# A change to a kernel

A Trainium2 kernel in Tile. Each change is traced through the code before it is run; then its result is given, and at the end why.

## The inputs

From the reference program:

~~~python
D_MODEL = 1024
BATCH = 1
SEQ = 512
DEPTH = 1
D_RNN = 1280
RNN_BLOCKS = 10
RNN_BW = D_RNN // RNN_BLOCKS
CONV_W = 4
LRU_C = 8.0
N_HEADS = 8
HEAD_DIM = 128
D_ATT = N_HEADS * HEAD_DIM
KV_RANK = 256
IDX_HEADS = 8
IDX_DIM = 64
TOPK_MAX = 256
Q_BLOCK = 128
IDX_SCALE = IDX_DIM ** -0.5 * IDX_HEADS ** -0.5
ATT_SCALE = HEAD_DIM ** -0.5
N_GROUPS = 4
EXP_PER_GROUP = 8
N_EXPERTS = N_GROUPS * EXP_PER_GROUP
TOP_K_INNER = 2
D_EXPERT = 512
MOE_BLOCK = 128
N_BRANCH = 2
EPS = 1e-6
SPLITS = (D_RNN, D_RNN, D_ATT, KV_RANK, IDX_HEADS * IDX_DIM, IDX_DIM, IDX_HEADS, N_BRANCH * D_MODEL)
D_IN = sum(SPLITS)
DEPTH_2 = 2
GRID_W = 64
NA_HEADS = 8
NA_HEAD_DIM = 64
NA_WIDTH = NA_HEADS * NA_HEAD_DIM
NA_WIN_ROWS = 8
NA_WIN_COLS = 16
NA_COL_BLOCK = NA_WIN_COLS
NA_KEY_COL_BLOCK = 2 * NA_WIN_COLS
DIFF_HEADS = 4
DIFF_HEAD_DIM = 64
DIFF_QK_WIDTH = DIFF_HEADS * 2 * DIFF_HEAD_DIM
DIFF_V_WIDTH = DIFF_HEADS * 2 * DIFF_HEAD_DIM
MLA_HEADS = 8
MLA_NOPE_DIM = 64
MLA_V_DIM = 64
def setup_inputs(seed=0):
    out = dict(first_inputs(seed))
    for name, value in second_inputs(seed + 1).items():
        if name != "x":
            out[name + "_2"] = value
    return out
def setup_inputs(seed=0):
    import zlib
    import numpy as np
    out = dict(_drawn_inputs(seed))
    spreads = {}
    factors = {'b_mod': 3.206,
     'norm1_g': 5.235,
     'conv_b': 6.79,
     'b_rg_a': 8.0,
     'b_rg_x': 8.0,
     'kv_norm_g': 8.0,
     'norm2_g': 7.306,
     'b_group': 7.373,
     'b_expert': 8.0,
     'final_g': 5.48,
     'b_gate_2': 8.0,
     'na_rpb_2': 8.0,
     'diff_lambda_2': 6.224,
     'diff_subln_g_2': 8.0,
     'mla_q_norm_g_2': 8.0,
     'mla_kv_norm_g_2': 8.0,
     'w_mla_qb_2': 5.013,
     'w_mla_kvb_2': 2.988}
    for name, (base, spread) in spreads.items():
        noise = np.random.default_rng([zlib.crc32(name.encode()), seed]).standard_normal(out[name].shape)
        drawn = base * np.exp(spread * noise) if base else spread * noise
        out[name] = __import__('jax').numpy.asarray(drawn.astype(out[name].dtype))
    for name, factor in factors.items():
        out[name] = (out[name] * factor).astype(out[name].dtype)
    return out
~~~

## The kernel

This version passes the check below. Parts that the changes do not touch are left out, as marked.

~~~python
import math
from contextlib import ExitStack
import numpy as np
import concourse.bass as bass
import concourse.tile as tile
from concourse import mybir
from concourse.bass import ds
F32 = mybir.dt.float32
F32R = mybir.dt.float32r
BF16 = mybir.dt.bfloat16
I32 = mybir.dt.int32
AF = mybir.ActivationFunctionType
OP = mybir.AluOpType
AX = mybir.AxisListType.X
PSUM = bass.MemoryType.PSUM
DRAM = bass.MemoryType.DRAM
# ... lines 17 to 22 left out
def constants():
# ... lines 24 to 37 left out
    for name, rot in (("rope8", 16), ("rope16", 32)):
# ... lines 39 to 41 left out
        cs = np.stack([np.cos(ang), np.sin(ang)], 0).astype(np.float32)
        c[name] = np.ascontiguousarray(cs.transpose(2, 0, 1, 3))
    m = np.zeros((128, 4, 32), np.float32)
    for n in range(4):
        ks = min(max(16 * n - 8, 0), 32)
        for q in range(128):
            qc = 16 * n + q // 8
            ws = min(max(qc - 8, 0), 48)
# ... lines 50 to 53 left out
def build(ctx, tc, I, out, dbg=None):
    nc = tc.nc
    V, S, G, PE = nc.vector, nc.scalar, nc.gpsimd, nc.tensor
    cp = ctx.enter_context(tc.tile_pool(name="cp", bufs=1))
    sb = ctx.enter_context(tc.tile_pool(name="sb", bufs=1))
    pp = ctx.enter_context(tc.tile_pool(name="pp", bufs=1, space=PSUM))
    dr = ctx.enter_context(tc.tile_pool(name="dr", bufs=1, space=DRAM))
    load = nc.sync.dma_start
    NB = dict(PG=24, PT=6, SG=5, SA=7, LO=4, RAW=3, WH=3, WL=3, SM=24)
    uid = [0]
    def t_(shape, dt, tag, name):
        uid[0] += 1
        return sb.tile(shape, dt, tag=tag, bufs=NB[tag], name=f"{name}_{uid[0]}")
    def pg(name, dt=F32R, shape=(128, 2, 512)):
        return t_(list(shape), dt, "PG", name)
    def pt_(name, dt=F32R, shape=(128, 2, 512)):
        return t_(list(shape), dt, "PT", name)
    def weave(*streams):
        live = [[g, n, 0] for g, n in streams]
# ... lines 73 to 96 left out
    def sa(name, w=512, dt=F32):
        return t_([128, w], dt, "SA", name)
    def sm(name, w, dt=F32):
        return t_([128, w], dt, "SM", name)
# ... lines 101 to 103 left out
    def trp(name):
        return mmp(name, "tr")
    def const(name, shape, dt=F32):
        return cp.tile(list(shape), dt, name=name)
    def f(ap):
        return ap.bitcast(F32)
    def split(hi, lo, src, eng=None):
        S.copy(hi, src)
        (eng or V).tensor_tensor(lo, src, f(hi), OP.subtract)
# ... lines 113 to 130 left out
    def columns(specs, tag):
        rows = t_([128, 128], F32, "SG", f"rows{tag}")
# ... lines 133 to 138 left out
        ps = trp(f"rowst{tag}")
# ... lines 140 to 254 left out
    class FM:
        def __init__(self, W, xs, base, end, eng=None):
# ... lines 257 to 285 left out
        def tile(self, c0, w=128, name="fm"):
            o = self.fetch(c0)
            ps = mmp(name)
            kt = len(self.xs)
            for (k0, g), raw in zip(self.kgs, self.raws):
                hi = t_([128, g, w], F32R, "WH", "wh")
                lo = t_([128, g, w], F32R, "WL", "wl")
                split(hi, lo, raw[:, :, o:o + w], self.eng)
                xs = self.xs[k0:k0 + g]
                mmk(ps[0:w, :], [((hi[:, k], lo[:, k]), (x[:, 0], x[:, 1])) for k, x in enumerate(xs)],
                    k0 == 0, k0 + g == kt)
            return ps
    class TM:
        def __init__(self, kt, W, c0, n, name="tm", lead=0, tail=0):
# ... lines 300 to 314 left out
        def piece(self, p, page=None):
            k0, k1, g1 = p
            raw = self.fetch(k0)
# ... lines 318 to 324 left out
        def prepare(self):
            if self.first is None:
                self.first = [self.piece(p) for p in self.pieces[:self.lead]]
            return self
        def run(self, xs, evac, nxt=None):
            n, kt = self.n, self.kt
            pss = [None] * 4
            def products(i, k, g, hi, lo):
                if pss[i] is None:
                    pss[i] = mmp(f"{self.name}{i}")
                tk = slice(i * 128, (i + 1) * 128)
# ... lines 336 to 357 left out
    def dense_tm_g(xs, W, c0, n, evac, name="tm", **k):
        yield from TM(len(xs), W, c0, n, name, **k).run(xs, evac)
    def lagging(gen, later, lag=1):
        for _ in gen:
# ... lines 362 to 366 left out
        for _ in dense_tm_g(*a, **k):
# ... lines 368 to 380 left out
    for i in range(4):
        sq = t_([128, 1024], F32, "WH", "sq")
        ms = sm("ms", 1)
        S.activation(sq, xt[i], AF.Square, accum_out=ms)
        V.tensor_scalar(ms, ms, 1.0 / 1024, 1e-6, OP.mult, OP.add)
        S.activation(xt[i], xt[i], AF.Copy, scale=rsqrt(ms, 1))
# ... lines 387 to 392 left out
    def mod_weights(j):
        raws = []
        k0 = 0
        while k0 < 8:
            big = PLAN[j][k0 // 2]
            g = 4 if big else 2
            raw = t_([128, g, 2, 256], F32, "RAW" if big else "PT", "raw")
# ... lines 400 to 405 left out
    def index_weights(j):
        raw = pg("qiw", F32)
# ... lines 408 to 420 left out
        ps = trp("modc")
# ... lines 422 to 437 left out
    def index_queries(j, raw):
# ... lines 439 to 441 left out
        for m in range(4):
            cs = slice(m * 128, m * 128 + 128)
# ... lines 444 to 464 left out
        S.activation(c, ps, AF.Copy, scale=r)
# ... lines 466 to 469 left out
    ps = fm.tile(4352, 72)
# ... lines 471 to 476 left out
    ps = trp("wit")
# ... lines 478 to 555 left out
        ps = fmx.tile(128 * b)
        y = sa("xc")
        S.activation(y, ps, AF.Identity, bias=col["conv_b"][:, b:b + 1], scale=col["conv_w"][:, 30 + b:31 + b])
# ... lines 559 to 572 left out
        S.activation(t, pr, AF.Sigmoid, bias=col["b_rg_a"][:, b:b + 1])
        S.activation(gx, pi, AF.Sigmoid, bias=col["b_rg_x"][:, b:b + 1])
        G.tensor_tensor(gx, gx, y, OP.mult)
        keep.append((b, t, gx))
    def rg_decay(keep):
# ... lines 578 to 589 left out
        ys = []
# ... lines 591 to 602 left out
        ps = fmg.tile(1280 + 128 * b)
        g2 = sg("g2")
        S.activation(g2, ps, AF.Square, scale=math.sqrt(0.044715))
        V.scalar_tensor_tensor(g2, g2, 1.0, ps, OP.add, OP.mult)
        S.activation(g2, g2, AF.Tanh, scale=math.sqrt(2.0 / math.pi))
# ... lines 608 to 612 left out
    def rg_lru():
        prev = []
        for g in range(6):
# ... lines 616 to 627 left out
            if g < 5:
                prev = rg_decay(keep)
# ... lines 630 to 645 left out
    def mod_rows(m0, m1):
        for m in range(m0, m1):
            a = pt_("macc", F32, (128, 1024))
            c0 = 2048 + m * 1024
            for k in range(8):
                raw = pg("raw", F32, (128, 1024))
# ... lines 652 to 658 left out
            for hf in range(2):
                cs = slice(hf * 512, hf * 512 + 512)
# ... lines 661 to 692 left out
    Bd = dr.tile([16, 128, 512], F32, name="Bd")
# ... lines 694 to 698 left out
    for l in range(2):
# ... lines 700 to 704 left out
        ls = const(f"ls{l}", [128, 2])
        V.tensor_reduce(ls, lp.rearrange("p (a b) -> p a b", a=2), AX, OP.add)
        exp_small(ls, ls, 2)
        nlam = const(f"nlam{l}", [128, 1])
# ... lines 709 to 711 left out
        sgc = const(f"sgc{l}", [128, 1])
# ... lines 713 to 716 left out
    def queries(h):
        ps = fmq.tile(2560 + 128 * h)
        p = pg("qT")
        split(p[:, 0], p[:, 1], ps)
        qT[h] = p
    def gate_b():
        for d in range(10, 16):
            gate(d)
            yield
    att = []
    kv = {}
    def latent_kv(g):
        raw = t_([128, 2, 2, 256], F32, "RAW", "raw")
        for n, nm in enumerate(("w_uk", "w_uv")):
            load(raw[:, n], I[nm][0].rearrange("(k p) h d -> p k (h d)", p=128)[:, :, g * 256:g * 256 + 256])
        hi = t_([128, 2, 2, 256], F32R, "WH", "wh")
        lo = t_([128, 2, 2, 256], F32R, "WL", "wl")
        split(hi, lo, raw)
        kps, vps = [], []
        for hh in range(2):
            ps = mmp("ak")
            ks = slice(hh * 128, (hh + 1) * 128)
            mmk(ps, [((hi[:, 0, k, ks], lo[:, 0, k, ks]), (cT[k][:, 0], cT[k][:, 1])) for k in range(2)], True, True)
            p = pg("kP")
            split(p[:, 0], p[:, 1], ps)
            kps.append(p)
        for u in range(2):
            ps = mmp("av")
            for m in range(2):
                tk = slice((2 * u + m) * 128, (2 * u + m + 1) * 128)
                mmk(ps[:, m * 256:(m + 1) * 256], [((cT[k][:, 0, tk], cT[k][:, 1, tk]), (hi[:, 1, k], lo[:, 1, k]))
                                                   for k in range(2)], True, True)
            p = pg("vP")
            split(p[:, 0], p[:, 1], ps)
# ... lines 751 to 753 left out
    def att_score(h, i):
# ... lines 755 to 763 left out
        ps = trp("as")
        tk = slice(i * 128, (i + 1) * 128)
        mm3(ps[:, 0:n], (q[:, 0, tk], q[:, 1, tk]), (kP[:, 0, 0:n], kP[:, 1, 0:n]), True, True)
        if i % 2 == 0:
            Pr["bm"] = t_([128, 2, 512], F32, "LO", "bm")
# ... lines 769 to 771 left out
        mx = sm("mx", 1)
        V.tensor_reduce(mx, bm, AX, OP.max)
        V.tensor_scalar(mx, mx, -1.0, -SHIFT, OP.mult, OP.add)
        su = sm("su", 1)
        S.activation(bm, bm, AF.Sigmoid, bias=mx, accum_out=su)
# ... lines 777 to 779 left out
    def att_out(h, j):
        n = 512 - 128 * j
        b = trp("apt")
        for i in range(j, 4):
            PE.transpose(b[:, (i - j) * 128:(i - j + 1) * 128], Pr[h, i][:, j * 128:(j + 1) * 128], ident)
        pt = pt_("pt")
        split(pt[:, 0, 0:n], pt[:, 1, 0:n], b[:, 0:n])
        return lambda: att_products(h, j, pt)
    def att_products(h, j, pt):
# ... lines 789 to 792 left out
        hd = slice((h % 2) * 128, (h % 2) * 128 + 128)
        mm3(po[:, j * 128:512], (vP[j][:, 0, hd], vP[j][:, 1, hd]), (pt[:, 0, 0:n], pt[:, 1, 0:n]), j == 0, j == 3)
        if j == 3:
            p = pg("att")
            split(p[:, 0], p[:, 1], po)
# ... lines 798 to 801 left out
    for d in range(8):
        ps = fmb.tile(128 * d)
# ... lines 804 to 808 left out
        G.tensor_tensor(v, v, a, OP.add)
        p = pg("mT")
        hi, lo = (p[:, n].rearrange("p (c r) -> p r c", r=8) for n in range(2))
        split(hi, lo, v.rearrange("p (r c) -> p r c", r=8))
        mT.append(p)
    def row(name, src):
        t = pg(name, F32, (128, 1024))
        load(t, src.partition_broadcast(128))
        return t
    g1R = row("g1R", mod_d[0])
    carved = [None, 1024]
    def carve(name, shape, dt=F32):
        n = int(np.prod(shape[1:]))
        if carved[1] + n > 1024:
            carved[0], carved[1] = carve_pages.pop(0), 0
        a = carved[0][:, carved[1]:carved[1] + n]
        carved[1] += n
        if len(shape) == 3:
            a = a.rearrange("p (a b) -> p a b", b=shape[2])
        elif len(shape) == 4:
            a = a.rearrange("p (a b c) -> p a b c", b=shape[2], c=shape[3])
        return a if dt == F32 else a.bitcast(dt)
# ... lines 831 to 840 stand in the diff
        h1.append(x)
    iota = carve("iota", [128, 128])
    load(iota, I["k_iota"])
    aid = const("aid", [128, 4, 2])
    load(aid, I["k_aid"])
    trif = sg("trif", 128)
    load(trif, I["k_tri"])
    tri = const("tri", [128, 128], BF16)
    V.tensor_copy(tri, trif)
    oneb = const("oneb", [128, 128], BF16)
    V.memset(oneb, 1.0)
    sh2R = row("sh2R", mod_d[1])
    sc2R = row("sc2R", mod_d[2])
    u2_d = dr.tile([512, 1024], F32, name="u2_d")
    wge = t_([128, 8, 36], F32, "SG", "wge")
    load(wge[:, :, 0:4], I["w_group"][0].rearrange("(k p) n -> p k n", p=128))
    load(wge[:, :, 4:36], I["w_expert"][0].rearrange("(k p) n -> p k n", p=128))
    wgh = t_([128, 8, 36], F32R, "SG", "wgh")
    wgl = t_([128, 8, 36], F32R, "SG", "wgl")
    split_sb(wgh, wgl, wge)
    bge = const("bge", [36, 1])
# ... lines 862 to 866 left out
    def ev_mix(hf):
        cs = slice(hf * 512, hf * 512 + 512)
        def ev(i, ps):
            t = sg("mixt")
            V.tensor_tensor(t, ps, g1R[:, cs], OP.mult)
            V.tensor_tensor(h1[i][hf], h1[i][hf], t, OP.add)
            sts[i] = bn_part(h1[i][hf], sts.get(i), hf, 2)
            if hf == 0:
                hss[i] = pt_("u2", F32, (128, 1024))
            G.tensor_tensor(hss[i][:, cs], h1[i][hf], sc2R[:, cs], OP.mult)
            if hf:
                modulated(i)
        return ev
    def modulated(i):
        r = rms_of(bn_done(sts[i]), 1e-6)
        u = hss[i]
        for hf in range(2):
            cs = slice(hf * 512, hf * 512 + 512)
            V.scalar_tensor_tensor(u[:, cs], u[:, cs], r, sh2R[:, cs], OP.mult, OP.add)
        later.append(lambda: logits(i, u))
    def logits(i, u):
# ... lines 888 to 890 left out
        for q in range(2):
            b = trp("u2t")
            for k in range(4):
                PE.transpose(b[:, k * 128:(k + 1) * 128], u[:, (4 * q + k) * 128:(4 * q + k + 1) * 128], ident)
            p = pt_("u2T")
            split(p[:, 0], p[:, 1], b)
            for k in range(4):
                cs = slice(k * 128, k * 128 + 128)
                ks.append(((wgh[:, 4 * q + k], wgl[:, 4 * q + k]), (p[:, 0, cs], p[:, 1, cs])))
        mmk(lg[0:36, i * 128:(i + 1) * 128], ks, True, True)
    for hf in range(2):
        lagging(dense_tm_g(mT, I["w_out"][0], hf * 512, 512, ev_mix(hf), "mix", tail=3 * hf), later, 2)
    rio = carve("rio", [128, 32])
    V.tensor_scalar(rio, iota[:, 0:32], -1.0, 32.0, OP.mult, OP.add)
    lgs = sg("lgs")
    S.activation(lgs[0:36, :], lg[0:36, :], AF.Identity, bias=bge)
    ps = trp("lgt")
    for i in range(4):
        PE.transpose(ps[:, i * 36:(i + 1) * 36], lgs[0:36, i * 128:(i + 1) * 128], ident[0:36, 0:36])
    lt = carve("lt", [128, 4, 36])
    V.tensor_copy(lt, ps[:, 0:144].rearrange("p (i n) -> p i n", n=36))
    def bc(ap, n):
        return ap.unsqueeze(2).to_broadcast([128, 4, n])
    def br(ap, n):
        return ap.unsqueeze(1).to_broadcast([128, 4, n])
    def first_max(vals, n, name, oh):
        mx = carve(name + "m", [128, 4])
        V.tensor_reduce(mx, vals, AX, OP.max)
        V.tensor_tensor(oh, vals, bc(mx, n), OP.is_equal)
# ... lines 920 to 922 left out
        V.tensor_tensor(oh, oh, bc(ix, n), OP.is_equal)
# ... lines 924 to 930 left out
    V.tensor_tensor(es.rearrange("p i (g e) -> p i g e", g=4), lt[:, :, 4:36].rearrange("p i (g e) -> p i g e", g=4),
                    pen.unsqueeze(3).to_broadcast([128, 4, 4, 8]), OP.add)
# ... lines 933 to 936 left out
    ob = const("ob", [128, 4, 32], BF16)
    V.tensor_tensor(ob, oh[:, :, 0], oh[:, :, 1], OP.add)
    ps = trp("rank")
    for i in range(4):
        for k in range(i + 1):
            PE.matmul(ps[:, i * 32:(i + 1) * 32], tri if k == i else oneb, ob[:, k], start=k == 0, stop=k == i)
    for k in range(4):
        PE.matmul(ps[:, 128:160], oneb, ob[:, k], start=k == 0, stop=k == 3)
    cnt = const("cnt", [128, 1])
    V.tensor_reduce(cnt, ps[:, 128:160], AX, OP.max)
    cnti = const("cnti", [128, 1], I32)
    V.tensor_copy(cnti, cnt)
    rank = const("rank", [128, 4, 2])
    rt = sg("rt", 256).rearrange("p (i j n) -> p i j n", i=4, j=2)
    V.tensor_tensor(rt, oh, ps[:, 0:128].rearrange("p (i n) -> p i n", n=32).unsqueeze(2).to_broadcast([128, 4, 2, 32]), OP.mult)
    V.tensor_reduce(rank, rt, AX, OP.add)
    pay = const("pay", [128, 4, 2, 32], F32R)
    payg = const("payg", [128, 4, 2, 64], F32R)
    for j in range(2):
        V.tensor_tensor(pay[:, :, j], oh[:, :, j], bc(aid[:, :, j], 32), OP.mult)
    CAP = 64
    slot_tiles = [(const(f"tok{n}", [128, w], I32), const(f"ids{n}", [128, w], I32), const(f"gts{n}", [128, w]))
                  for n, w in enumerate((16, 32))]
    def halves(dst, src, paired):
# ... lines 961 to 963 left out
        return [(dst[0:CAP], s2[0:CAP, 0]), (dst[CAP:128], s2[CAP:128, 1])]
    def slots(tiles, base, paired):
        tok, ids, gt = tiles
# ... lines 967 to 970 left out
        R = pt_("R", F32R, (128, 8, 128))
        n = CAP if paired else 128
        for o in range(0, 128, n):
            V.tensor_tensor(R[:, :, o:o + n], iota[:, 0:n].unsqueeze(1).to_broadcast([128, 8, n]),
                            rb.rearrange("p i j -> p (i j)").unsqueeze(2).to_broadcast([128, 8, n]), OP.is_equal)
        ps = trp("slots")
        for m in range(8):
            PE.matmul(ps[:, 0:32], R[:, m], pay[:, m // 2, m % 2], start=m == 0, stop=m == 7)
        a = ps[:, 0:32]
        z = sg("sz", 32)
        V.tensor_scalar(z, a, 0.0, 1000000.0, OP.is_equal, OP.mult)
        V.scalar_tensor_tensor(z, z, -1.0, a, OP.add, OP.add)
        for d, s in halves(ids, z, paired):
            V.tensor_copy(d, s)
        V.tensor_scalar(tok, ids, 1, None, OP.logical_shift_right)
        def gates():
            ps = trp("slotg")
            for m in range(8):
                PE.matmul(ps[:, 0:64], R[:, m], payg[:, m // 2, m % 2], start=m == 0, stop=m == 7)
# ... lines 990 to 994 left out
        return tok, ids, gt, gates
    tok0, ids0, gt0, gates0 = slots(slot_tiles[0], 0, True)
    ge = carve("ge", [128, 4, 4])
    V.tensor_tensor(ge, gl, bc(gm, 4), OP.subtract)
    S.activation(ge, ge, AF.Sigmoid, bias=shiftc)
# ... lines 1000 to 1010 left out
    for j in range(2):
        S.activation(gate[:, :, j], ex, AF.Sigmoid, scale=1.0 - 2 * j)
        V.tensor_tensor(gate[:, :, j], gate[:, :, j], gw, OP.mult)
    gth = const("gth", [128, 4, 2], F32R)
    gtl = const("gtl", [128, 4, 2], F32R)
# ... lines 1016 to 1020 left out
    def normalizer(gcol, bcol, gvec, bvec, dst):
        gR = row("lng", gvec)
        bR = row("lnb", bvec)
        pages = []
        def norm(i, v, mv, var, later=None):
            r, nm = ln_stat(mv, var)
            if gcol is None:
                eng = V if i == 3 else G
                for cs in (slice(0, 512), slice(512, 1024)):
                    S.activation(v[:, cs], v[:, cs], AF.Identity, bias=nm, scale=r)
                    eng.tensor_tensor(v[:, cs], v[:, cs], gR[:, cs], OP.mult)
                    eng.tensor_tensor(v[:, cs], v[:, cs], bR[:, cs], OP.add)
                    load(dst(i)[:, :, cs], v[:, cs])
                return
            S.activation(v, v, AF.Identity, bias=nm, scale=r)
            if later is None:
# ... lines 1037 to 1039 left out
        def turn(i, v):
            if not pages:
                pages.extend(pg("xT") for _ in range(8))
            tk = slice(i * 128, (i + 1) * 128)
            for q in range(2):
                b = trp("xt")
                s = sg("xs")
                for k in range(4):
                    PE.transpose(b[:, k * 128:(k + 1) * 128], v[:, (4 * q + k) * 128:(4 * q + k + 1) * 128], ident)
                for k in range(4):
                    kk, c = 4 * q + k, slice(k * 128, k * 128 + 128)
                    S.activation(s[:, c], b[:, c], AF.Identity, bias=bcol[:, kk:kk + 1], scale=gcol[:, kk:kk + 1])
                    split(pages[kk][:, 0, tk], pages[kk][:, 1, tk], s[:, c])
            G.tensor_tensor(v, v, gR, OP.mult)
            G.tensor_tensor(v, v, bR, OP.add)
            load(dst(i), v)
        return norm, pages
    def with_eps(mv, eps):
        v = sm("bvr", 1)
        V.tensor_scalar(v, mv[:, 1:2], eps, None, OP.add)
# ... lines 1060 to 1066 stand in the diff
        G.memset(x, 0.0)
# ... lines 1068 to 1082 stand in the diff
        xl = pt_("xl", F32R, (128, 8, 128))
        for q in range(2):
            b = trp("xgt")
            for k in range(4):
                PE.transpose(b[:, k * 128:(k + 1) * 128], xg[:, (4 * q + k) * 128:(4 * q + k + 1) * 128], ident)
            split(xh[:, 4 * q:4 * q + 4], xl[:, 4 * q:4 * q + 4], b.rearrange("p (k n) -> p k n", n=128))
        return xh, xl
    def expert_in(W1, W3, xh, xl):
        pss = []
# ... lines 1092 to 1098 stand in the diff
                split(hi, lo, raw)
                mmk(ps, [((xh[:, 2 * q + k], xl[:, 2 * q + k]), (hi[:, k], lo[:, k])) for k in range(2)],
# ... lines 1101 to 1107 stand in the diff
        hp = pt_("hp")
# ... lines 1109 to 1115 stand in the diff
            split(hi, lo, raw)
            for m in range(2):
# ... lines 1118 to 1128 stand in the diff
        xT = pt_("xx", F32, (128, 8, 128))
        cols = xg.rearrange("p (a j) -> p j a", j=8)
        for q in range(2):
            b = trp("xgt")
            for k in range(4):
                PE.transpose(b[:, k * 128:(k + 1) * 128], cols[:, 4 * q + k], ident)
            (V.tensor_copy if q else S.copy)(xT[:, 4 * q:4 * q + 4].rearrange("p k n -> p (k n)"), b)
        return xT
    def both(ps, lhs, rhs, start, stop):
# ... lines 1138 to 1144 stand in the diff
            ps = mmp("e1")
            for q in range(4):
                ws = []
                for h in range(2):
                    raw = t_([128, 2, 512], F32, ("PG", "PG", "WH", "WL")[q], "w13")
                    load(raw, W[h][:, 2 * q:2 * q + 2])
# ... lines 1151 to 1159 stand in the diff
            PE.transpose(b[:, k * 128:(k + 1) * 128], cols[:, k], ident)
# ... lines 1161 to 1205 stand in the diff
            gates()
# ... lines 1207 to 1224 stand in the diff
        V.tensor_scalar(mx, mx, -scale, -SHIFT, OP.mult, OP.add)
        su = sm("su", 1)
        S.activation(dst, ps, AF.Sigmoid, bias=mx, scale=scale, accum_out=su)
        V.reciprocal(su, su)
        return su
    def p_transposed(Ps, j, name):
        b = trp(name)
        for i in range(4):
            PE.transpose(b[:, i * 128:(i + 1) * 128], Ps[i][:, j * 128:(j + 1) * 128], ident)
        p = pt_("pt")
        split(p[:, 0], p[:, 1], b)
        return p
    def rope_rows(t, sl, half, tab, nh, i0, ni):
        x1 = t[:, :, :, sl:sl + half]
        x2 = t[:, :, :, sl + half:sl + 2 * half]
        cs = tab[:, 0, i0:i0 + ni].unsqueeze(2).to_broadcast([128, ni, nh, half])
        sn = tab[:, 1, i0:i0 + ni].unsqueeze(2).to_broadcast([128, ni, nh, half])
        w = ni * nh * half
# ... lines 1243 to 1245 left out
        V.tensor_tensor(x1, x1, cs, OP.mult)
        V.tensor_tensor(x1, x1, tmp[0], OP.subtract)
        V.tensor_tensor(x2, x2, cs, OP.mult)
        V.tensor_tensor(x2, x2, tmp[1], OP.add)
    def layer(l, xT, nav_tm, x_in, x_mid, x_out):
        w_in2 = I["w_in_2"][l]
        m_d = dr.tile([8, 128, 512], F32, name=f"m_d{l}")
        t_d = dr.tile([24, 128, 512], F32, name=f"t_d{l}")
        fq = FM(w_in2, xT, 0, 512)
        fk = FM(w_in2, xT, 512, 1024)
# ... lines 1256 to 1262 left out
        def ev_nav(i, ps):
            p = pg("nav")
            split(p[:, 0], p[:, 1], ps)
            nav[i * 128] = p
        for _ in nav_tm.run(xT, ev_nav):
            pass
        for o in (64, 192, 320):
            p = pg("nav")
# ... lines 1271 to 1275 left out
        def na_score(u, _):
            h, n2 = u // 2, u % 2
            if n2 == 0:
                if h % 2 == 0:
                    na_qk(h // 2)
                nP["bt"] = sa("nab")
# ... lines 1282 to 1284 left out
            ps = trp("nas")
            ps3 = ps.rearrange("p (n r c) -> p n r c", n=2, r=8)
            s = sa("nasm")
            s3 = s.rearrange("p (n r c) -> p n r c", n=2, r=8)
            for m in range(2):
                n = 2 * n2 + m
                ks = min(max(16 * n - 8, 0), 32)
                tk = slice(n * 128, n * 128 + 128)
                mm_stacked(ps3[:, m], q, kv[:, :, ks:ks + 32], h % 2, tk)
                off = (16, 8, 8, 0)[n]
                bv = bt.rearrange("p (r c) -> p r c", c=64)[:, :, off:off + 32]
                G.tensor_tensor(s3[:, m], bv, colmask[:, n].unsqueeze(1).to_broadcast([128, 8, 32]), OP.add)
            V.scalar_tensor_tensor(s, ps, 0.125, s, OP.mult, OP.add)
            mx = sm("mx2", 2)
            V.tensor_reduce(mx, s.rearrange("p (n k) -> p n k", n=2), AX, OP.max)
            V.tensor_scalar(mx, mx, -1.0, -SHIFT, OP.mult, OP.add)
            su = sm("su2", 2)
            for m in range(2):
                S.activation(s[:, m * 256:(m + 1) * 256], s[:, m * 256:(m + 1) * 256], AF.Sigmoid,
                             bias=mx[:, m:m + 1], accum_out=su[:, m:m + 1])
            V.reciprocal(su, su)
            P = sa("naP")
# ... lines 1307 to 1310 left out
        def na_av(u, _):
            b = trp("napt")
            for c in range(4):
                PE.transpose(b[:, c * 128:(c + 1) * 128], nP[u][:, c * 128:(c + 1) * 128], ident)
            pt = pt_("napt")
            split(pt[:, 0], pt[:, 1], b)
            return lambda: na_products(u, pt)
        def na_products(u, pt):
            h, n2 = u // 2, u % 2
            hc = slice(h * 64, h * 64 + 64)
# ... lines 1321 to 1330 left out
            if n2:
                if h % 2 == 0:
                    nP["of"] = sa("naof")
                of = nP["of"]
                S.copy(of[64 * (h % 2):64 * (h % 2) + 64], po[0:64])
                if h % 2:
                    p = pg("na_out")
                    split_sb(p[:, 0], p[:, 1], of)
                    na_out.append(p)
        fgs = [FM(w_in2, xT, 3744 + 1024 * b, 3744 + 1024 * (b + 1)) for b in range(3)]
# ... lines 1341 to 1346 left out
        def gates(b, dst, ds_=range(8)):
            for d in ds_:
                load(t_d[dst + d], gate(b, d))
                yield
        def branch(b, xs, src, mT=None):
            fb = FM(I["w_branch_2"][l, b], xs, 0, 1024)
            for d in range(8):
# ... lines 1354 to 1357 left out
                if b:
                    m = sg("ml")
                    load(m, m_d[d])
                    G.tensor_tensor(th, m, th, OP.add)
# ... lines 1362 to 1393 left out
        def df_score(h, i):
            q, kk = qk[0][h], qk[1][h]
            tk = slice(i * 128, (i + 1) * 128)
# ... lines 1397 to 1412 left out
        def df_products(h, j, pt):
# ... lines 1414 to 1418 left out
            if j == 3:
                sq = sa("dfsq")
# ... lines 1421 to 1473 left out
        def mla_kv():
# ... lines 1475 to 1477 left out
            for tt in (1, 0):
                raw = t_([128, 2, 8, 64], F32, "RAW", "raw")
                for k in range(2):
                    load(raw[:, k], wkv[:, k, tt])
                hi = t_([128, 2, 512], F32R, "WH", "wh")
                lo = t_([128, 2, 512], F32R, "WL", "wl")
                split(hi, lo, raw.rearrange("p k h d -> p k (h d)"))
                for i in range(4):
                    ps = mmp("mkv")
                    tk = slice(i * 128, (i + 1) * 128)
                    for k in range(2):
                        if tt:
                            mm3(ps, (ckT[k][:, 0, tk], ckT[k][:, 1, tk]), (hi[:, k], lo[:, k]), k == 0, k == 1)
                        else:
                            mm3(ps, (hi[:, k, tk], lo[:, k, tk]), (ckT[k][:, 0], ckT[k][:, 1]), k == 0, k == 1)
                    if tt:
                        p = pg("mv", shape=(128, 8, 2, 64))
                        split(p[:, :, 0], p[:, :, 1], ps.rearrange("p (h d) -> p h d", d=64))
                        lat["mv"].append(p)
                    else:
                        p = pg("kf")
                        split(p[:, 0], p[:, 1], ps)
                        lat["kf"].append(p)
                yield
        def mla_q(hg):
            qbs = [pg("qb", F32, (128, 2, 384)) for _ in range(2)]
# ... lines 1504 to 1506 left out
            yield from dense_tm_g(lat["cqT"], I["w_mla_qb_2"][l], hg * 384, 384, ev_qb, "qb")
# ... lines 1508 to 1510 left out
            yield
        mla_out = []
        mP = {}
        def mla_qk(h):
            krP, kf4, qb = lat["krP"], lat["kf"], lat["qb", h // 4]
            b = trp("qbt")
            for j in range(4):
                PE.transpose(b[0:96, j * 128:(j + 1) * 128], qb[j][:, (h % 4) * 96:(h % 4 + 1) * 96], ident)
            q = pt_("mq")
            split(q[0:96, 0], q[0:96, 1], b[0:96])
            kk = pt_("mk")
# ... lines 1522 to 1524 left out
        def mla_score(h, i):
# ... lines 1526 to 1530 left out
            tk = slice(i * 128, (i + 1) * 128)
            ps = mmp("ms")
            mm3(ps, (q[0:96, 0, tk], q[0:96, 1, tk]), (kk[0:96, 0], kk[0:96, 1]), True, True)
            if i % 2 == 0:
                mP["e"] = t_([128, 2, 512], F32, "LO", "me")
            e = mP["e"][:, i % 2]
            su = softmax_row(ps, 96.0 ** -0.5, e)
            if i % 2:
                S.activation(e, e, AF.Copy, scale=su)
# ... lines 1540 to 1545 left out
        def mla_products(h, j, pt):
# ... lines 1547 to 1549 left out
            def small():
                PE.matmul(po[0:64], mv[j][:, h, 0], pt[:, 1], start=False, stop=False)
            if j:
                small()
            PE.matmul(po, mv[j][:, h].rearrange("p s d -> p (s d)"), pt[:, 0], start=j == 0, stop=j == 3)
            if j == 0:
                small()
            if j == 3:
                if h % 2 == 0:
                    mP["of"] = sa("mof")
                of = mP["of"]
                of = of[64 * (h % 2):64 * (h % 2) + 64]
                S.copy(of, po[64:128])
                V.tensor_tensor(of, po[0:64], of, OP.add)
                of = mP["of"]
                if h % 2:
                    p = pg("mla_out")
                    split_sb(p[:, 0], p[:, 1], of)
# ... lines 1568 to 1570 left out
        for _ in df_project():
            pass
# ... lines 1573 to 1576 left out
        for _ in branch(2, mla_out, 8, mT):
            pass
        def residual(xs, W, src, name, norm, nxt=None):
            vs, sts, later = [], {}, []
            for i in range(4):
                v = pg("res", F32, (128, 1024))
                load(v, src[i * 128:(i + 1) * 128, :])
                vs.append(v)
            for hf in range(2):
                cs = slice(hf * 512, hf * 512 + 512)
                def ev(i, ps, cs=cs, hf=hf):
                    v = vs[i]
                    V.scalar_tensor_tensor(v[:, cs], v[:, cs], ALPHA, ps, OP.mult, OP.add)
                    sts[i] = bn_part(v[:, cs], sts.get(i), hf, 2)
                    if hf:
                        mv = bn_done(sts[i])
                        norm(i, v, mv, with_eps(mv, 1e-5), later)
                tm = TM(len(xs), W, hf * 512, 512, name, tail=4 * hf)
                lagging(tm.run(xs, ev, nxt if hf else None), later)
            return tm.next
        norm, xT = normalizer(col["ln1_g"][:, 8 * l:8 * l + 8], col["ln1_b"][:, 8 * l:8 * l + 8], I["ln1_g_2"][l], I["ln1_b_2"][l], rows_of(x_mid))
        residual(mT, I["w_out_2"][l], x_in, "mix2", norm)
        fgt = FM(I["w_ffn_in_2"][l], xT, 0, D_FF)
        fup = FM(I["w_ffn_in_2"][l], xT, D_FF, 2 * D_FF)
        hid = []
        first = fgt.early([(fgt, 0), (fup, D_FF), (fgt, 128)])
        for j in range(22):
            pgt = first.pop(0) if j < 2 else fgt.tile(128 * j)
            s = sg("ffs")
            S.activation(s, pgt, AF.Tanh, scale=0.5)
            V.scalar_tensor_tensor(s, s, 1.0, pgt, OP.add, OP.mult)
            pup = first.pop(0) if j < 1 else fup.tile(D_FF + 128 * j)
            V.scalar_tensor_tensor(s, s, 0.5, pup, OP.mult, OP.mult)
            p = (pg if j < 16 else pt_)("hid")
            split_sb(p[:, 0], p[:, 1], s)
            hid.append(p)
        norm, xT = normalizer(*((col["ln2_g"], col["ln2_b"]) if l == 0 else (None, None)), I["ln2_g_2"][l], I["ln2_b_2"][l], x_out)
        if l == 0:
# ... lines 1615 to 1636 stand in the diff
        V.tensor_scalar(v, ms, 1e-5 / 1024, 1e-11, OP.mult, OP.add)
        V.tensor_tensor(v, v, mv[:, 1:2], OP.add)
        norm(i, a, mv, v)
    xT, nav_tm = layer(0, xT, nav_tm, xres[0], xres[1], rows_of(xres[2]))
    o4 = out.rearrange("o (r c) d -> c (o r) d", r=8)
    layer(1, xT, nav_tm, xres[2], xres[3], lambda i: o4[16 * i:16 * i + 16])
_NAMES = ['x', 'c', 'w_mod', 'b_mod', 'norm1_g', 'w_in', 'conv_w', 'conv_b', 'w_rg_a', 'b_rg_a', 'w_rg_x', 'b_rg_x',
          'lru_lambda', 'kv_norm_g', 'w_uk', 'w_uv', 'w_rnn_out', 'w_att_out', 'w_out', 'norm2_g', 'w_group', 'b_group',
          'w_expert', 'b_expert', 'moe_w1', 'moe_w3', 'moe_w2', 'final_g', 'ln_in_g_2', 'ln_in_b_2', 'w_in_2', 'b_gate_2',
          'na_rpb_2', 'diff_lambda_2', 'diff_subln_g_2', 'mla_q_norm_g_2', 'mla_kv_norm_g_2', 'w_mla_qb_2',
          'w_mla_kvb_2', 'w_branch_2', 'w_out_2', 'ln1_g_2', 'ln1_b_2', 'w_ffn_in_2', 'w_ffn_out_2', 'ln2_g_2', 'ln2_b_2']
def kernel(**inputs):
    import concourse.bacc as _bacc
    from concourse.bass_utils import run_bass_kernel_spmd as _run
    nc = _bacc.Bacc("TRN2", target_bir_lowering=False, num_devices=1, dynamic_dma_scratch_size=4096)
    arrays, aps = {}, {}
    def add(key, a):
        a = np.ascontiguousarray(a)
# ... lines 1655 to 1665 left out
~~~

## The check

Each version is built for the chip and then run in the instruction-level simulator with its race detector on. The run must end, and the outputs must be finite and agree with the reference within bounds. A version can fail by a data race, a semaphore race, a deadlock, NaN or inf, wrong values, a read of memory that it has not written, or a refusal by the build. The simulator fills memory that was never written with NaN and refuses most reads of bytes that still belong to an earlier tile. Tile gives a tile its slot at its first write; tiles of one tag take their slots in the order in which the code first writes them, while other ready work may be reordered; a deadlock over slots is found when the kernel is built.

## Change 1, to the kernel above

~~~diff
--- before.py
+++ after.py
@@ -831,10 +831,11 @@
     carve_pages = [pg("carve", F32, (128, 1024))]
     for p in carve_pages:
         G.memset(p[:, 0:1], 0.0)
-    h1 = []
+    h1, h1t = [], []
     xv = I["x"][0].rearrange("(r c) d -> c r d", r=8)
     for i in range(4):
         x = t_([128, 2, 512], F32, "LO", "h1")
+        h1t.append(x.rearrange("p t n -> p (t n)"))
         x = [x[:, hf] for hf in range(2)]
         for hf in range(2):
             load(x[hf], xv[16 * i:16 * i + 16, :, hf * 512:hf * 512 + 512])
@@ -1060,7 +1061,6 @@
         return v
     def rows_of(t):
         return lambda i: t[i * 128:(i + 1) * 128, :]
-    Y_d = dr.tile([1024, 1024], F32, name="Y_d")
     NG = 2
     xgs = [pg("xg", F32, (128, 1024)) for _ in range(NG)]
     for x in xgs:
@@ -1068,15 +1068,38 @@
     def gather(tokc, xg):
         G.indirect_dma_start(out=xg, out_offset=None, in_=u2_d[:, :],
                              in_offset=bass.IndirectOffsetOnAxis(ap=tokc, axis=0), bounds_check=511, oob_is_err=False)
-    def scatter(y, idc):
-        G.indirect_dma_start(out=Y_d[:, :], out_offset=bass.IndirectOffsetOnAxis(ap=idc, axis=0), in_=y,
-                             in_offset=None, bounds_check=1023, oob_is_err=False)
     def hidden(p1, p3):
         hd = sg("hid")
         S.activation(hd, p1, AF.Tanh, scale=0.5)
         V.scalar_tensor_tensor(hd, hd, 1.0, p1, OP.add, OP.mult)
         V.scalar_tensor_tensor(hd, hd, 0.5, p3, OP.mult, OP.mult)
         return hd
+    def token_rows(tok, out):
+        V.tensor_copy(out[:, 0], tok)
+        for i in range(1, 4):
+            V.tensor_scalar(out[:, i], out[:, 0], -128.0 * i, None, OP.add)
+    def outputs(py, gtc, rows):
+        place = sa("place", 512, F32R)
+        V.tensor_tensor(place.rearrange("p (i n) -> p i n", n=128), iota[:, 0:128].unsqueeze(1).to_broadcast([128, 4, 128]),
+                        rows.unsqueeze(2).to_broadcast([128, 4, 128]), OP.is_equal)
+        y = pt_("y", F32, (128, 1024))
+        yh = pt_("yh", F32R, (128, 1024))
+        yl = pt_("yl", F32R, (128, 1024))
+        for m in range(2):
+            cs = slice(m * 512, m * 512 + 512)
+            V.scalar_tensor_tensor(y[:, cs], py[m], gtc, g2R[:, cs], OP.mult, OP.mult)
+            split(yh[:, cs], yl[:, cs], y[:, cs])
+        def combine():
+            for i in range(4):
+                for m in range(2):
+                    cs = slice(m * 512, m * 512 + 512)
+                    ps = trp("cmb")
+                    pl = place[:, i * 128:(i + 1) * 128]
+                    PE.matmul(ps, pl, yl[:, cs], start=True, stop=False)
+                    PE.matmul(ps, pl, yh[:, cs], start=False, stop=True)
+                    V.tensor_tensor(h1[i][m], h1[i][m], ps, OP.add)
+                    yield
+        return combine()
     def tokens(tokc, xg):
         gather(tokc, xg)
         xh = pt_("xh", F32R, (128, 8, 128))
@@ -1092,7 +1115,7 @@
         for W in (W1, W3):
             ps = mmp("e1")
             for q in range(4):
-                raw = pg("w13", F32)
+                raw = t_([128, 2, 512], F32, "RAW", "w13")
                 load(raw, W[q * 256:(q + 1) * 256, :].rearrange("(k p) n -> p k n", p=128))
                 hi = t_([128, 2, 512], F32R, "WH", "wh")
                 lo = t_([128, 2, 512], F32R, "WL", "wl")
@@ -1101,7 +1124,7 @@
                     q == 0, q == 3)
             pss.append(ps)
         return hidden(*pss)
-    def expert_out(hd, W2, idc, gtc):
+    def expert_out(hd, W2):
         b = trp("hdt")
         for k in range(4):
             PE.transpose(b[:, k * 128:(k + 1) * 128], hd[:, k * 128:(k + 1) * 128], ident)
@@ -1109,7 +1132,7 @@
         split(hp[:, 0], hp[:, 1], b)
         py = [mmp("e2") for _ in range(2)]
         for k in range(4):
-            raw = pg("w2r", F32, (128, 1024))
+            raw = t_([128, 1024], F32, "RAW", "w2r")
             load(raw, W2[k * 128:(k + 1) * 128, :])
             hi = t_([128, 1024], F32R, "WH", "wh")
             lo = t_([128, 1024], F32R, "WL", "wl")
@@ -1118,11 +1141,7 @@
                 cs = slice(m * 512, m * 512 + 512)
                 ks = slice(k * 128, k * 128 + 128)
                 mm3(py[m], (hp[:, 0, ks], hp[:, 1, ks]), (hi[:, cs], lo[:, cs]), k == 0, k == 3)
-        y = pt_("y", F32, (128, 1024))
-        for m in range(2):
-            S.activation(y[:, m * 512:m * 512 + 512], py[m], AF.Copy, scale=gtc)
-        G.tensor_tensor(y, y, g2R, OP.mult)
-        scatter(y, idc)
+        return py
     def pair_tokens(j):
         xg = xgs[j % NG]
         gather(tok0[:, j:j + 1], xg)
@@ -1138,7 +1157,7 @@
         for h in range(2):
             hs = slice(CAP * h, CAP * h + CAP)
             PE.matmul(ps[hs], lhs[:, hs], rhs[h], start=start, stop=stop)
-    def pair_in(j, xT):
+    def pair_in(j, xT, beside):
         pss = []
         for nm in ("moe_w1", "moe_w3"):
             W = [I[nm][0, 2 * j + h].rearrange("(p a) n -> p a n", a=8) for h in range(2)]
@@ -1151,9 +1170,19 @@
                     ws.append(raw)
                 for k in range(2):
                     both(ps, xT[:, 2 * q + k], [w[:, k] for w in ws], q + k == 0, q + k == 4)
+                next(beside, None)
             pss.append(ps)
         return hidden(*pss)
-    def pair_out(j, hd, last):
+    def pair_loads(j):
+        W = [I["moe_w2"][0, 2 * j + h].rearrange("(p a) n -> p a n", a=4) for h in range(2)]
+        ws = []
+        for k in range(4):
+            for h in range(2):
+                raw = pg("w2r", F32, (128, 1024))
+                load(raw, W[h][:, k])
+                ws.append(raw)
+        return ws
+    def pair_out(j, hd, ws):
         b = trp("hdt")
         cols = hd.rearrange("p (a j) -> p j a", j=4)
         for k in range(4):
@@ -1161,45 +1190,16 @@
         hp = sg("hp")
         S.copy(hp, b)
         py = [mmp("e2") for _ in range(2)]
-        W = [I["moe_w2"][0, 2 * j + h].rearrange("(p a) n -> p a n", a=4) for h in range(2)]
         for k in range(4):
-            ws = []
-            for h in range(2):
-                raw = pg("w2r", F32, (128, 1024))
-                load(raw, W[h][:, k])
-                ws.append(raw)
             for m in range(2):
                 cs = slice(m * 512, m * 512 + 512)
-                both(py[m], hp[:, k * 128:k * 128 + 128], [w[:, cs] for w in ws], k == 0, k == 3)
-        y = pt_("y", F32, (128, 1024))
-        gtc = gt0[:, j:j + 1]
-        for m in range(2):
-            cs = slice(m * 512, m * 512 + 512)
-            if last:
-                V.scalar_tensor_tensor(y[:, cs], py[m], gtc, g2R[:, cs], OP.mult, OP.mult)
-            else:
-                S.activation(y[:, cs], py[m], AF.Copy, scale=gtc)
-        if not last:
-            G.tensor_tensor(y, y, g2R, OP.mult)
-        scatter(y, ids0[:, j:j + 1])
+                both(py[m], hp[:, k * 128:k * 128 + 128], [w[:, cs] for w in ws[2 * k:2 * k + 2]], k == 0, k == 3)
+        return outputs(py, gt0[:, j:j + 1], rows0[:, :, j])
     def nav_weights(l):
         return TM(8, I["w_in_2"][l], 1024, 512, "nav", lead=3)
     g2R = row("g2R", mod_d[3])
-    Yv = Y_d.rearrange("(t j) d -> t j d", j=2)
     xres = [dr.tile([512, 1024], F32, name=f"xres{n}") for n in range(4)]
-    prev = None
-    xs = pair_tokens(0)
-    for j in range(17):
-        hd = None
-        if j < 16:
-            hd = pair_in(j, xs)
-        if j < 15:
-            xs = pair_tokens(j + 1)
-        if prev is not None:
-            pair_out(j - 1, prev, j == 16)
-        prev = hd
-    most = nc.values_load(cnti[0:1, 0:1], min_val=0, max_val=512,
-                          skip_runtime_bounds_check_because="a count of at most 512 tokens")
+    most = None
     def more(base):
         with tc.If(most > base):
             tok, ids, gt, gates = slots(slot_tiles[1], base, False)
@@ -1207,18 +1207,44 @@
             with tc.For_i(0, 32, 1) as e:
                 tk = sm("tkc", 1, I32)
                 V.tensor_copy(tk, tok[:, ds(e, 1)])
-                ic = sm("idc", 1, I32)
-                V.tensor_copy(ic, ids[:, ds(e, 1)])
                 gc = sm("gtc", 1)
                 V.tensor_copy(gc, gt[:, ds(e, 1)])
+                rows = sm("tkr", 4).rearrange("p (i n) -> p i n", n=1)
+                token_rows(tk, rows)
                 def w(nm):
                     return I[nm][0, ds(e, 1)].rearrange("o k n -> (o k) n")
                 hd = expert_in(w("moe_w1"), w("moe_w3"), *tokens(tk, xgs[0]))
-                expert_out(hd, w("moe_w2"), ic, gc)
+                for _ in outputs(expert_out(hd, w("moe_w2")), gc, rows[:, :, 0]):
+                    pass
             if base + 128 < T:
                 more(base + 128)
-    nav_tm = nav_weights(0)
+    rows0 = const("rows0", [128, 4, 16])
+    token_rows(tok0, rows0)
+    nav_tm = None
+    beside = iter(())
+    prev = None
+    xs = pair_tokens(0)
+    for j in range(17):
+        hd = None
+        if j < 16:
+            hd = pair_in(j, xs, beside)
+        if j < 15:
+            xs = pair_tokens(j + 1)
+        if prev is not None:
+            for _ in beside:
+                pass
+            ws = pair_loads(j - 1)
+            if j == 16:
+                fgR = row("fgR", I["final_g"])
+                nav_tm = nav_weights(0)
+            beside = pair_out(j - 1, prev, ws)
+        prev = hd
+    for _ in beside:
+        pass
+    most = nc.values_load(cnti[0:1, 0:1], min_val=0, max_val=512,
+                          skip_runtime_bounds_check_because="a count of at most 512 tokens")
     more(CAP)
+    nav_tm.prepare()
     def softmax_row(ps, scale, dst, n=512):
         mx = sm("mx", 1)
         V.tensor_reduce(mx, ps, AX, OP.max)
@@ -1615,22 +1641,12 @@
             return xT, residual(hid, I["w_ffn_out_2"][l], x_mid, "ffo", norm, nxt=lambda: nav_weights(1))
         residual(hid, I["w_ffn_out_2"][l], x_mid, "ffo", norm)
     lat0 = {}
-    nav_tm.prepare()
-    ys = [[pg("yy", F32, (128, 1024)) for _ in range(2)] for _ in range(4)]
-    for i in range(4):
-        for j in range(2):
-            load(ys[i][j], Yv[128 * i:128 * i + 128, j])
-        if i == 0:
-            fgR = row("fgR", I["final_g"])
     norm, xT = normalizer(col["ln_in_g"], col["ln_in_b"], I["ln_in_g_2"], I["ln_in_b_2"], rows_of(xres[0]))
     for i in range(4):
-        y = ys[i]
-        a = y[0]
-        (G if i else V).tensor_tensor(a, a, y[1], OP.add)
-        for hf in range(2):
-            V.tensor_tensor(a[:, hf * 512:hf * 512 + 512], a[:, hf * 512:hf * 512 + 512], h1[i][hf], OP.add)
+        a = h1t[i]
         ms = sm("ssq", 1)
-        S.activation(y[1], a, AF.Square, accum_out=ms)
+        sq = pt_("sq", F32, (128, 1024))
+        S.activation(sq, a, AF.Square, accum_out=ms)
         V.tensor_tensor(a, a, fgR, OP.mult)
         mv = bn(a, 1024)
         v = sm("msq", 1)
~~~

### Trace

1. Inventory, in diff order.
 - `h1t` keeps a flat [128,1024] view of each of the four LO tiles.
 - `Y_d` and `scatter` go.
 - `token_rows` makes fp32 copies of `tok` minus 0, 128, 256, 384.
 - `outputs` adds `place` (SA, F32R), `y`, `yh`, `yl` (PT) and a generator with eight yields that adds `trp("cmb")` banks into `h1`.
 - `expert_in`/`expert_out` raws move from PG to RAW; `expert_out` returns `py`.
 - `pair_in` steps `beside`; `pair_loads` takes eight PG pages; `pair_out` ends in `outputs`.
 - `more` drops `ic`, adds `rows` (SM, 4 wide).
 - `rows0` is a new constant; the pair loop, `values_load`, `fgR` and the `nav_tm` constructor move; `nav_tm.prepare()` directly follows `more(CAP)`.
 - The tail drops the `ys` pages, works in `h1t[i]`, and takes `sq` from PT.

2. Names. `outputs` contains `yield` only inside the nested `combine`, so its body runs at the call and `return combine()` hands back a suspended generator. It reads `g2R`, `iota`, `h1`. `g2R = row(...)` stands before the first call in the pair loop. `more` reads `most` from the enclosing function. It is `None` at definition and bound by `values_load` before `more(CAP)`. `nav_tm` is None until j = 16 and bound there, before `prepare`. `rows0` is written by `token_rows(tok0, rows0)` before j = 1.

3. Do the shapes agree? `rows0` is [128,4,16]; `out[:, 0]` is [128,16] like `tok0`. `rows0[:, :, j]` is [128,4], and broadcasts to [128,4,128]. In the loop `rows` is [128,4,1], `out[:, 0]` is [128,1] like `tk`, and `rows[:, :, 0]` is [128,4]. `place` is viewed as [128,4,128], so block i is columns 128i to 128i+127. These fit.

4. Does the matmul place rows properly? The product is `pl.T @ yh`: contraction over the 128 slots, output row = token within tile i. A slot with tok = 200 has rows 200, 72, -56, -184; only i = 1 matches, at column 72, so it adds to h1[1] row 72 = token 200. The removed path wrote row id = 2·tok + j and read `Yv[128 * i:128 * i + 128, j]` into `ys[i][j]`, then added `h1[i]` to it, which is the same token mapping. Both choices of one token are now sums into the same row, in the same matmul when both experts lie in one pair. The sum is wanted.

5. Empty slots were formerly dropped by the bounds check. What do they do now? With a = 0, z = 1e6, then z - 1 + a = 999999, and tok = 499999 after the shift. rows are 499999, 499871, 499743, 499615, exact in fp32 and equal to no iota value 0..127, so `place` is zero there. Zero times y needs y finite: `xg` was memset to 0 and later holds earlier gathered rows, so it is finite. The gate comes from a matmul over `payg`; its last copy into `gt` is in omitted lines, but the old code already scaled every lane by it. On the printed lines no NaN source appears.

6. Precision. `yh` is the F32R copy and `yl` the remainder against `f(hi)`. 0 and 1 are exact in `place`. The `yl` matmul has start=True, `yh` has start=False, stop=True, onto the same 512 fp32 columns, one bank. By the Trainium skill's page on PSUM, the first clears the bits and the second adds. The order is right.

7. An accumulation group of `e1` is open while `next(beside, None)` issues `cmb` groups. Do they share a bank? `mmp` and `trp` give distinct tiles, and live PSUM tiles are padded to a bank each, so start=True on `cmb` cannot clear `e1`'s bits. The number of `tr` slots is in omitted lines. Each `cmb` tile is read by the V add issued right behind it, so one slot would suffice for progress.

8. Generator trips.
 - j = 0: empty iterator, no `prev`, `xs` for pair 1.
 - j = 1: `pair_in(1)`, `xs` for pair 2, `pair_loads(0)`, `pair_out(0)`.
 - j = 2: `pair_in(2)` steps eight times (2 matrices × 4 q), which executes all eight (i, m) bodies of pair 0; the drain only finishes it.
 - j = 15: `pair_in(15)` combines pair 13, then outputs 14.
 - j = 16: no `pair_in`, so the `for _ in beside` loop drains 14, then `pair_out(15)`; the final loop drains 15.
 All sixteen pairs are combined once.

9. PT, six slots. Steady order is xx(j+1), y, yh, yl. When xx(j+1) is first written, the readers of the earlier yh/yl have been issued in `pair_in(j)`. At most xx plus y, yh, yl are live. In `more`, `R` is last read by `gates()`, and one trip takes xh, xl, hp, y, yh, yl, six in sequence, each one's readers before the next trip. `sq` follows them. No tile waits on a reader written later.

10. PG, 24 slots. Lasting pages are carve, `g2R`, two `xg`, later `fgR`: 5. `pair_loads` holds 8, and `pair_in` rotates pages consumed inside its own call. 13 plus a few stays under 24. Later the eight `yy` pages are gone, so the normalizer has more room. `place` uses one of seven SA slots.

11. RAW, three slots, is the sharp place. `nav_weights(0)` is built at j = 16 and consumed at `prepare`, after `more`, and `expert_in` now takes RAW inside. If the constructor fetches three RAW tiles, the loop could never get one. Its lines are omitted. The printed facts: `(k0, k1, g1)` separates a raw's base from the piece in it, and the RAW slot is 8 KiB ([128,4,2,256] fp32), which is four k-rows of 512 columns; kt = 8 then needs two raws, leaving one slot. One is enough for `expert_in`, since each raw is read by `split` before the next load. The question stays open to the extent of the unseen constructor, but nothing printed shows a third tile.

12. LO, four slots, all held by h1. Their last reader moves from the add to `load(dst(i), v)` in the same loop. The next printed LO writer is `mP["e"]` inside `layer`, emitted afterwards. `h1t` aliases the same tile as `h1[i][hf]`, so the V adds are ordered before the Square.

13. Operands. `scalar_tensor_tensor(y, py[m], gtc, g2R)` and the `h1 += ps` add have one PSUM input each; GpSimd touches no PSUM. Only V and S write `yh`/`yl`/`place`, to SBUF. The `tkr` tile is 16 bytes in SM. `rows0` adds 256 bytes per partition, the only clear growth; the constant total cannot be formed from the print.

14. The removed DRAM round trip takes its read-after-write dependency with it; no other reader of `Y_d` remains. `u2_d` is still only read by gathers. `prepare` stands at the same emission point as before, since the definition of `layer` emits nothing.

15. Weighing. No certain fault was met. The riskiest new access is RAW inside `more` beside the prefetched nav weights; the 8 KiB slot with kt = 8 closes it at two of three slots, as far as printed lines go. The next is the `h1` accumulation, closed by `place` being zero for 499999 and by the eight steps per `pair_in`. The forecast is a pass, with a slot deadlock as the main alternative.

Verdict before the run: it passes the check (chance of passing: 80 in 100).

### Result

The version deadlocked.

~~~text
DeadlockException: Deadlock detected!
Tile w13_1813_8446 (needed by I-8373, BassTileConditionalBlock from kernel.py::1204) is waiting for a slot of tag 'RAW' of pool 'sb' (bufs=3); only 2 of that tag's slots are held (by raw_1781_8294, raw_1782_8296), but this control-flow block can't start until as many are free as its body uses.
If the tiles on a line above must be live at the same time, raise bufs= for their tag or give some of them another tag.
  line 1678, in kernel: with tile.TileContext(nc) as tc, ExitStack() as ctx:
~~~

## Trying a fix

The message says that `w13`, inside the conditional block, waits for tag RAW (bufs=3): `raw_1781` and `raw_1782` hold two slots, and the block starts only when as many are free as its body uses. The change moved the raws of `expert_in` (eight per trip) and `expert_out` (four) from PG to RAW, so with twelve tiles a trip the body likely counts for all three slots. The two holders are likely those of `nav_weights(0)`, built at j = 16 and first read at `nav_tm.prepare()` after `more(CAP)`; the block waits for them, and they for code behind it. Step 11 let one free slot suffice. A repair must keep RAW out of the body or the nav raws out of its way. Returning the raws to PG keeps the early nav loads.

~~~diff
--- before.py
+++ after.py
@@ -1116,5 +1116,5 @@
             ps = mmp("e1")
             for q in range(4):
-                raw = t_([128, 2, 512], F32, "RAW", "w13")
+                raw = pg("w13", F32)
                 load(raw, W[q * 256:(q + 1) * 256, :].rearrange("(k p) n -> p k n", p=128))
                 hi = t_([128, 2, 512], F32R, "WH", "wh")
@@ -1133,5 +1133,5 @@
         py = [mmp("e2") for _ in range(2)]
         for k in range(4):
-            raw = t_([128, 1024], F32, "RAW", "w2r")
+            raw = pg("w2r", F32, (128, 1024))
             load(raw, W2[k * 128:(k + 1) * 128, :])
             hi = t_([128, 1024], F32R, "WH", "wh")
~~~

The body then takes no RAW slot, so the two nav raws may stay held. It asks for up to twelve PG slots a trip; carve, `g2R`, two `xg` and `fgR` hold five of 24, leaving nineteen, one fewer than the passing kernel had. PT is tighter: xh, xl, hp, y, yh, yl need all six, but the pair loop's tiles are read before the block. A hidden fault in the accumulation into `h1` is the remaining risk. Chance of passing: 83 in 100.

The patched version deadlocked.

~~~text
DeadlockException: Deadlock detected!
Tile raw_2154_9905 (needed by I-9906, InstDMACopy from kernel.py::271) is waiting for a slot of tag 'RAW' of pool 'sb' (bufs=3); all of that tag's slots are held by raw_1781_8294, raw_1782_8296, raw_2148_9864.
Tile w13_1813_8446 (needed by I-8373, BassTileConditionalBlock from kernel.py::1204) is waiting for a slot of tag 'PG' of pool 'sb' (bufs=24); only 4 of that tag's slots are held (by carve_960_4968, fgR_1780_8292, g2R_1059_5629, xg_1057_5625), but this control-flow block can't start until as many are free as its body uses.
If the tiles on a line above must be live at the same time, raise bufs= for their tag or give some of them another tag.
  line 1678, in kernel: with tile.TileContext(nc) as tc, ExitStack() as ctx:
~~~

### A second try, on top of the first

The first patch fell short: `w13` left RAW, but the same block now waits on PG, where the forecast's twelve slots were too few. The second line gives four of PG's 24 slots as held, by `carve`, `fgR`, `g2R` and one `xg`, so 20 free are not enough. Before the change the same raws went through with `carve`, `g2R` and `xg`, all used in the block, so 21 free sufficed. The body likely counts for every slot its outside tiles leave. The fourth page is `fgR`: the change loads it at j = 16, and its reader, the final normalization, is behind the block. The first line's RAW wait is a consequence, in code behind the block. A repair must first write `fgR` after `more(CAP)`; moving its row behind `prepare` restores the old order and keeps the nav loads early.

~~~diff
--- before.py
+++ after.py
@@ -1236,5 +1236,4 @@
             ws = pair_loads(j - 1)
             if j == 16:
-                fgR = row("fgR", I["final_g"])
                 nav_tm = nav_weights(0)
             beside = pair_out(j - 1, prev, ws)
@@ -1246,4 +1245,5 @@
     more(CAP)
     nav_tm.prepare()
+    fgR = row("fgR", I["final_g"])
     def softmax_row(ps, scale, dst, n=512):
         mx = sm("mx", 1)
~~~

PG then holds only `carve`, `g2R` and `xg` at the block, as in the passing kernel, and RAW holds the two nav raws, which the body no longer needs. PT wants all six slots with no outside holder, likely as before, and `place` takes one SA slot a level. Behind the block `fgR` follows `prepare`, with eight `yy` pages fewer than before. What remains is a fault hidden by the build, in the sums into `h1` or the tail. Chance of passing: 82 in 100.

The patched version passed the check.

The run confirms the two patches together; the first alone still deadlocked, the second was not tried alone, and the patched version was not run on a chip. For the check they cure the fault. Given up are RAW for the expert raws and the early `fgR` load. Try 1's forecast "two `xg`" is false: one was held, so four slots were taken and twenty were free, not nineteen. Try 2's "must" is too strong: another tag for `fgR` would also free PG. The body's demand remains a guess.

## Why change 1 failed

Both waits follow one rule, read from the messages: a control-flow block starts only when as many slots of a tag are free as its body uses, apart from those that tiles used in the block already hold, so a slot held then by a tile that the block does not use is not free for it, and here the tiles whose last reader stands behind the block could not give their slots up first. It held for `RAW` and then for `PG`. Before the change the nav raws were also held across `more(CAP)`, but the expert raws were in `PG`, and `fgR` was loaded only behind the block. The constructor of `TM` is among the left-out lines; that the two holders of `RAW` are the nav raws is read from their numbers, which directly follow `fgR_1780` as `nav_weights(0)` follows the `fgR` row.

On a chip. The build stops while the instructions are being ordered, so no program exists and nothing reaches a chip.

The trace in hindsight. Step 11 went wrong. It found the place and the right count of two held tiles, then closed with "One is enough for `expert_in`, since each raw is read by `split` before the next load." That treats the block like straight-line code, where a single slot can be recycled between loads. Nobody checked how a conditional block obtains its slots.

Step 15 repeats the closure, though it does name slot deadlock as the main alternative. Step 9 counts PT trip by trip for `more` with the same straight-line reasoning; no message names PT, but the step should have asked what is held at block entry. Step 10 lists `fgR` as a lasting page without asking whether the page is held at the block. That mattered once the expert raws were back in `PG`.

To carry over. When a change gives tiles inside a control-flow block, such as a Tile `If` body, a tag that is also used outside it, or holds a new tile of such a tag across the block, count the slots still held at the block's entry by tiles whose last reader stands in the block or after it. By these messages, the body's whole slot demand, less the slots that tiles used in the block already hold, must be free then, not just one slot to recycle, and that demand can exceed the tiles of one loop trip.
